# A change to a kernel

A Trainium2 kernel in raw Bass. Each change is traced through the code before it is run; then its result is given, and at the end why.

## The inputs

From the reference program:

~~~python
D_MODEL = 1024
BATCH = 1
SEQ = 256
DEPTH = 1
N_META = 16
D_MIX = D_MODEL
D_HYENA = D_MIX // 2
D_HGRN = D_MIX - D_HYENA
HYENA_ORDER = 2
SHORT_CONV = 3
FILTER_EMB = 33
FILTER_BANDS = (FILTER_EMB - 1) // 2
FILTER_HIDDEN = 64
DECAY_TARGET = 1e-2
FAST_DECAY_PCT = 0.3
SLOW_DECAY_PCT = 1.5
HGRN_HEAD_DIM = 128
HGRN_HEADS = D_HGRN // HGRN_HEAD_DIM
CHUNK = 64
N_GROUPS = 8
EXPERTS_PER_GROUP = 8
N_EXPERTS = N_GROUPS * EXPERTS_PER_GROUP
TOP_K = 2
D_EXPERT = D_MODEL // 2
MOE_BLOCK = 128
D_HYENA_PROJ = (HYENA_ORDER + 1) * D_HYENA
D_HGRN_PROJ = 5 * D_HGRN
D_IN_PROJ = D_HYENA_PROJ + D_HGRN_PROJ
EPS = 1e-6
DEPTH_2 = 2
N_MEM = 256
N_BRANCH = 5
BRANCH_WIDTH = D_MODEL // 2
N_HEADS = 4
HEAD_DIM = BRANCH_WIDTH // N_HEADS
SB_BLOCK = 128
GMLP_BLOCK = 128
GM_GROUPS = 4
CONV_WIDTH = 4
ROPE_BASE = 10000.0
_first_inputs = second_inputs
_narrow_inputs = second_inputs
_drawn_inputs = setup_inputs
def setup_inputs(seed=0):
    out = dict(first_inputs(seed))
    for name, value in second_inputs(seed + 1).items():
        if name != "x":
            out[name + "_2"] = value
    return out
def setup_inputs(seed=0):
    import zlib
    import numpy as np
    out = dict(_drawn_inputs(seed))
    spreads = {}
    factors = {'lb_bwd': 4.615,
     'b_fgate_2': 26.088,
     'hgrn_norm': 3.975,
     'filt_freq': 3.375,
     'hyena_norm': 2.772,
     'norm_ffn': 3.011}
    for name, (base, spread) in spreads.items():
        noise = np.random.default_rng([zlib.crc32(name.encode()), seed]).standard_normal(out[name].shape)
        drawn = base * np.exp(spread * noise) if base else spread * noise
        out[name] = jnp.asarray(drawn.astype(out[name].dtype))
    for name, factor in factors.items():
        out[name] = (out[name] * factor).astype(out[name].dtype)
    return out
~~~

## The kernel

This version passes the check below. Parts that the changes do not touch are left out, as marked.

~~~python
import math
from contextlib import ExitStack
import numpy as np
import concourse.bass as bass
from concourse import mybir
F32 = mybir.dt.float32
I32 = mybir.dt.int32
ALU = mybir.AluOpType
ACT = mybir.ActivationFunctionType
AX = mybir.AxisListType.X
P = 128
D = 1024
KD = D // P
SEQ = 256
META = 16
# ... lines 16 to 32 left out
LAYERS = 2
# ... lines 34 to 38 left out
PEELED = LAYERS * (NH + 2)
# ... lines 40 to 50 left out
LEAD, WOVEN, STRIPS, RAW = 8, 24, 32, 4
# ... lines 52 to 80 left out
def shape_constants():
# ... lines 82 to 84 left out
    c.add("ones", np.ones((P, P)))
# ... lines 86 to 163 left out
def layer_params(a, l):
    c = Pack()
    c.add("norm_pre", cols(a["norm_pre_2"][l]))
    c.add("norm_post", cols(a["norm_post_2"][l]))
# ... lines 168 to 173 left out
class Chain:
    def __init__(self, eng, sem):
        self.eng, self.sem, self.base, self.n = eng, sem, 0, 0
    def tick(self, ins):
        self.n += 1
        ins.then_inc(self.sem, 1)
    def link(self, ins):
        self.tick(ins)
        self.eng.wait_ge(self.sem, self.base + self.n)
# ... lines 183 to 200 left out
def norm_sum(pe, ones, squares, n, out, done):
    for k in range(n):
        last = pe.matmul(out, ones, squares[:, k, :], start=(k == 0), stop=(k == n - 1))
    last.then_inc(done, 1)
def norm_rstd(act, chain, out, total, width, eps, done):
    chain.link(act.activation(out, total, ACT.Ln, bias=eps, scale=1.0 / width))
    act.activation(out, out, ACT.Exp, scale=-0.5).then_inc(done, 1)
def build_program(nc, d, spot):
    with ExitStack() as ctx:
        named = {}
        def sem(name):
            if name not in named:
                named[name] = nc.alloc_semaphore(name)
            return named[name]
        ring = ctx.enter_context(nc.sbuf_tensor("ring", [P, RING, WSLOT], F32))
# ... lines 216 to 218 left out
        ps = ctx.enter_context(nc.psum_tensor("ps", [P, 8, 512], F32))
# ... lines 220 to 226 left out
        rstd = lay.take(T)
        w_param2 = sum(w for _, w in spot["layer"].values())
        param2 = lay.take(LAYERS * w_param2)
# ... lines 230 to 237 left out
        ident, ones, eps = C("ident"), C("ones"), C("eps")
# ... lines 239 to 289 left out
        for l in range(LAYERS):
# ... lines 291 to 354 left out
        ml_rows_out = nc.dram_tensor("ml_rows_out", (LAYERS, 4, 2 * SEQ), F32, kind="Internal").ap()
# ... lines 356 to 361 left out
        post_sq = lw.take(KD, SEQ)
        x_gain = merged
        assert lw.at <= (RING - RING2) * WSLOT
        post = y_all.rearrange("p a b c -> p (a b c)")[:, 0:KD * SEQ].rearrange("p (a b) -> p a b", b=SEQ)
        JEXP_AT = {"sb_z": (0, 1), "xa_z": (4, 1), "ml_z": (8, 1), "rt_z": (12, 2), "gm_z": (13, 2)}
        JEXPS = 20
        def P2(l, name, i=0, rows=P, row=0):
            at, w = spot["layer"][name]
            return param2[row:row + rows, l * w_param2 + at + i:l * w_param2 + at + i + 1]
        def LC(name):
            at, w = spot["late"][name]
            return late[:, at:at + w]
        def job_done(eng, j):
            eng.wait_ge(sem("job"), j + 1)
        def evacuated(eng, j):
            if j >= 0:
                eng.wait_ge(sem(f"job_out{j % 2}"), j // 2 + 1)
        w3_in = [nc.alloc_semaphore(f"w3_in{i}") for i in range(RING2)]
        def bank_of(name, j):
            return (4 if name == "gm_v" else 0) + j % 2
        def unit_evacuated(eng, plan, name):
            last = 1 if name in ON_TOKENS else 3
            if plan.step[name] == 1:
                evacuated(eng, plan.job(name, last - 1))
            evacuated(eng, plan.job(name, last))
        def unit_slot(u):
            return ring[:, SLOT2[u % RING2], :]
        def layer_unit(sp, u):
            width = 3072 if any(plan.merge_unit <= u < plan.out_unit for plan in plans) else WSLOT
            sp.dma_start(unit_slot(u)[:, 0:width], d["w_layers"][u, :, 0:width]).then_inc(w3_in[u % RING2], 16)
        def layers_sync(sp):
            for u in range(RING2, len(all_ends)):
                job_done(sp, all_ends[u - RING2] - 1)
                layer_unit(sp, u)
            out = d["out"].rearrange("(k p) t -> p k t", p=P)
            for k in range(0, KD, 2):
                sp.wait_ge(sem("x_out"), (LAYERS - 1) * KD + k + 2)
                sp.dma_start(out[:, k:k + 2, :], x_tok[:, k:k + 2, :]).then_inc(sem("out"), 16)
            sp.wait_ge(sem("out"), 16 * KD // 2)
        def layers_pe(pe):
            for plan in plans:
                l, job = plan.l, plan.job
                def w(name, per, k):
                    pe.wait_ge(sem(name), l * per + k)
                def unit_in(u):
                    pe.wait_ge(w3_in[u % RING2], 16 * (u // RING2 + 1))
                def strip(name, s, lhs=an):
                    u = plan.unit_at[name]
                    if s == 0:
                        unit_in(u)
                    t = unit_slot(u).rearrange("p (s k m) -> p s k m", s=4, k=KD)
                    j = job(name, s)
                    evacuated(pe, j - 2)
                    for k in range(KD):
                        if (name, s) == ("sb_q", 0):
                            w("pre_n", KD, k + 1)
                        last = pe.matmul(ps[:, j % 2, 0:SEQ], t[:, s, k, :], lhs[:, k, :], start=(k == 0), stop=(k == KD - 1))
                    last.then_inc(sem("job"), 1)
                def on_tokens(name, m, lhs=an):
                    u = plan.unit_at[name]
                    if m == 0:
                        unit_in(u)
                    t = unit_slot(u).rearrange("p (s k m) -> p s k m", s=4, k=KD)
                    j = job(name, m)
# ... lines 426 to 442 left out
                last = pe.matmul(ps[:, 3, 0:SEQ], ones, an[:, 0, :], start=True, stop=True)
                if l == 0:
                    last = pe.matmul(ps[:, 3, SEQ:2 * SEQ], ones, post_sq[:, 0, :], start=True, stop=True)
# ... lines 446 to 448 left out
                for m in range(2):
                    last = pe.matmul(ps[:, 2, m:m + 1], rstd[0:1, m * P:(m + 1) * P], ones[0:1, 0:1], start=True, stop=True)
# ... lines 451 to 475 left out
                for hd in range(NH):
# ... lines 477 to 482 left out
                    pe.matmul(bank[:, P:SEQ], ones, sb_sp[:, SEQ:3 * P], start=False, stop=True, skip_group_check=True).then_inc(sem("sr_ps"), 1)
# ... lines 484 to 546 left out
                for hd in range(NH):
# ... lines 548 to 554 left out
                    causal_sum(ps[:, 4 + hd % 2, SEQ:2 * SEQ], lambda kt: ones, ml_w[:, hd % 2, :]).then_inc(sem("mo_ps"), 1)
# ... lines 556 to 593 left out
                    evacuated(pe, j - 2)
                    for k in range(KD):
                        last = pe.matmul(ps[:, j % 2, 0:SEQ], t[:, k, :], an[:, k, :], start=(k == 0), stop=(k == KD - 1))
                    last.then_inc(sem("job"), 1)
                    if c == 0:
                        w(*{4: ("xa_y", NH, NH), 0: ("sb_y", NH, NH), 1: ("ml_y", 1, 1), 3: ("rt_y", 1, 1), 2: ("gm_y", 1, 1)}[n])
                    evacuated(pe, j - 1)
                    for k in range(4):
                        last = pe.matmul(ps[:, (j + 1) % 2, 0:SEQ], t[:, KD + k, :], y_all[:, n, k, :], start=(k == 0), stop=(k == 3))
                    last.then_inc(sem("job"), 1)
                    if p == 0:
                        head_var("rth", 2)
                w("merged", PAIRS, PAIRS - NBR)
                for i in range(KD):
                    u = plan.out_unit + i // 4
                    if i % 4 == 0:
                        unit_in(u)
                    t = unit_slot(u).rearrange("p (s k m) -> p s k m", s=4, k=KD)
                    j = plan.out_at + i
                    evacuated(pe, j - 2)
                    for k in range(KD):
                        if i == 0 and k == KD - 1:
                            w("merged", PAIRS, PAIRS)
                        last = pe.matmul(ps[:, j % 2, 0:SEQ], t[:, i % 4, k, :], merged[:, k, :], start=(k == 0), stop=(k == KD - 1))
                    last.then_inc(sem("job"), 1)
                w("post_sum", 1, 1)
                pe.matmul(ps[:, 2, 0:SEQ], ones, post_sq[:, 0, :], start=True, stop=True).then_inc(sem("ss_post"), 1)
        def layers_act(act):
            lc = Chain(act, sem("act_layer_chain"))
            act.preload_act_table_set(LN_EXP)
            link = lc.link
            for plan in plans:
                l, job = plan.l, plan.job
                def w(name, per, k):
                    act.wait_ge(sem(name), l * per + k)
                def take(name, i, dst, scale=None):
                    j = job(name, i)
                    job_done(act, j)
                    src = ps[:, j % 2, :] if name in ON_TOKENS else ps[:, j % 2, 0:SEQ]
                    if name == "sb_v":
                        scale = pre_col[:, i:i + 1]
                    ins = act.copy(dst, src) if scale is None else act.mul(dst, src, scale)
                    ins.then_inc(sem(f"job_out{j % 2}"), 1)
                def exp_neg(name, i):
                    j = job(name, i)
                    job_done(act, j)
                    act.activation(esig[:, j % 2, :], ps[:, j % 2, 0:SEQ], ACT.Exp, scale=-1.0).then_inc(sem("jexp"), 1)
                if l == 0:
                    for k in range(KD):
                        act.activation(an[:, k, :], x_tok[:, k, :], ACT.Square, scale=P1("norm_final", k)).then_inc(sem("sq_pre"), 1)
                        act.activation(post_sq[:, k, :], x_tok[:, k, :], ACT.Square).then_inc(sem("sq_last"), 1)
                else:
                    for k in range(KD):
                        act.wait_ge(sem("x_out"), (l - 1) * KD + k + 1)
                        act.mul(x_gain[:, k, :], x_tok[:, k, :], P2(l, "norm_pre", k)).then_inc(sem("x_gain"), 1)
                        act.activation(an[:, k, :], x_tok[:, k, :], ACT.Square).then_inc(sem("sq_pre"), 1)
                for dst, name in ((w_if, "w_if"), (gm_ws, "gm_ws")):
                    act.dma_start(xr(dst), d[name][l]).then_inc(sem("in_layer"), 16)
                act.dma_start(xr(gm_rows), d["gm_rows"][l].partition_broadcast(P)).then_inc(sem("in_rows"), 16)
                if l == 0:
                    act.dma_start(late, d["late"]).then_inc(sem("in_late"), 16)
                w("ss_pre", 1, 1)
                norm_rstd(act, lc, rstd[:, 0:SEQ], ps[:, 3, 0:SEQ], D, eps if l else C("eps_squared"), sem("pre_r"))
                if l == 0:
                    norm_rstd(act, lc, esig[:, 0, :], ps[:, 3, SEQ:2 * SEQ], D, eps, sem("final_r"))
                w("col_ps", 1, 1)
                act.copy(pre_col, ps[:, 2, 0:2]).then_inc(sem("pre_col"), 1)
                w("pre_col", 1, 1)
                for m in range(2):
                    j = job("gm_v", m)
                    job_done(act, j)
                    ins = act.activation(gm_v[:, m, :], ps[:, bank_of("gm_v", j), :], ACT.Gelu_apprx_tanh, scale=pre_col[:, m:m + 1])
                    ins.then_inc(sem(f"job_out{j % 2}"), 1)
                act.preload_act_table_set(LN_EXP)
                for i in range(2):
                    take("sb_v", i, sb_v[:, i, :])
                for i in range(4):
                    take("sb_q", i, sb_q[:, i, :], SCALE)
                w("gm_var", 1, 1)
                link(act.activation(gm_mv[:, :, 1], gm_mv[:, :, 1], ACT.Ln, bias=eps))
                act.activation(gm_mv[:, :, 1], gm_mv[:, :, 1], ACT.Exp, scale=-0.5).then_inc(sem("gm_r"), 1)
                for i in range(4):
                    take("sb_k", i, sb_k[:, i, :])
                def sb_softplus(hd):
                    w("sz_ps", NH, hd + 1)
                    act.copy(sb_z[:, hd % 2, :], ps[:, 2 + hd % 2, 0:3 * P]).then_inc(sem("sb_zc"), 1)
# ... lines 680 to 684 left out
                    act.activation(sb_sp, sb_sp, ACT.Ln, bias=ones[:, 0:1]).then_inc(sem("sb_ln"), 1)
# ... lines 686 to 704 left out
                for hd in range(NH):
                    take("ml_q", hd, wide[:, hd, 3:3 + SEQ])
                    w("xt_ps", NH, hd + 1)
                    act.copy(xr(xa_t[:, hd % 2]), ps[:, 4 + hd % 2, :]).then_inc(sem("xa_t"), 1)
# ... lines 709 to 715 left out
                link(act.activation(wide_flat, wide_flat, ACT.Ln, bias=ones[:, 0:1]))
# ... lines 717 to 720 left out
                act.activation(ml_g[0:4, 2, :], ml_g[0:4, 2, :], ACT.Ln, bias=ones[0:4, 0:1]).then_inc(sem("mg_l"), 1)
                take("ml_v", 1, ml_v[:, 1, :])
                for i in range(4):
                    j = job("ml_o", i)
                    job_done(act, j)
                    act.activation(ml_o[:, i, :], ps[:, j % 2, 0:SEQ], ACT.Exp, scale=-1.0).then_inc(sem(f"job_out{j % 2}"), 1)
# ... lines 727 to 735 left out
                act.copy(ml_col, ps[:, 3, 0:8]).then_inc(sem("ml_col"), 1)
# ... lines 737 to 760 left out
                head_rstd("mlh", 6)
                take("rt_v", 1, rt_v[:, 1, :])
                for i in range(4):
                    take("gm_u", i, gm_u[:, i, :])
                unit_evacuated(act, plan, "gm_u")
                act.activation(xr(gm_u), xr(gm_u), ACT.Gelu_apprx_tanh).then_inc(sem("gm_gelu"), 1)
                act.preload_act_table_set(LN_EXP)
                for hd in range(NH):
                    exp_neg("rt_z", hd)
                    exp_neg("gm_z", hd)
                    w("rt_h", NH, hd + 1)
                    act.activation(hn_sq[:, hd, :], rt_q[:, hd, :], ACT.Square).then_inc(sem("rth_sq"), 1)
                for p in range(PAIRS):
                    j = plan.merge_at + 2 * p
                    job_done(act, j)
                    if p >= 2:
                        w("merged", PAIRS, p - 1)
                    else:
                        evacuated(act, job("rt_z", NH - 1))
                        evacuated(act, job("gm_z", NH - 1))
                    act.activation(esig[:, p % 2, :], ps[:, j % 2, 0:SEQ], ACT.Exp, scale=-1.0).then_inc(sem(f"job_out{j % 2}"), 1)
                    if p == 1:
                        head_rstd("rth", 2)
                for i in range(KD):
                    j = plan.out_at + i
                    job_done(act, j)
                    act.activation(post_sq[:, i, :], ps[:, j % 2, 0:SEQ], ACT.Square).then_inc(sem("post_sq"), 1)
                    act.copy(post[:, i, :], ps[:, j % 2, 0:SEQ]).then_inc(sem(f"job_out{j % 2}"), 1)
                w("ss_post", 1, 1)
                norm_rstd(act, lc, rstd[:, 0:SEQ], ps[:, 2, 0:SEQ], D, eps, sem("post_r"))
        def layers_dve(dve):
            vc = Chain(dve, sem("dve_layer_chain"))
            link, tick = vc.link, vc.tick
            link(dve.tensor_scalar(mean_of, ones, 1.0 / P, None, ALU.mult))
            for plan in plans:
                l, job = plan.l, plan.job
                def w(name, per, k):
                    dve.wait_ge(sem(name), l * per + k)
                def gate(name, i, dst):
                    j = job(name, i)
                    at, step = JEXP_AT[name]
                    w("jexp", JEXPS, at + i * step + 1)
                    e = esig[:, j % 2, :]
                    link(dve.tensor_scalar(e, e, 1.0, None, ALU.add))
                    if name == "ml_z":
                        link(dve.scalar_tensor_tensor(e, ml_o[:, i, :], 1.0, e, ALU.add, ALU.mult))
                    link(dve.reciprocal(e, e))
                    if name == "gm_z":
                        link(dve.tensor_tensor(e, dst[:, i, :], e, ALU.mult))
                    dve.tensor_tensor(dst[:, i, :], ps[:, j % 2, 0:SEQ], e, ALU.mult).then_inc(sem(f"job_out{j % 2}"), 1)
                if l == 0:
                    for k in range(KD):
                        dve.tensor_scalar(x_gain[:, k, :], x_tok[:, k, :], P1("norm_final", k), P2(l, "norm_pre", k), ALU.mult, ALU.mult).then_inc(sem("x_gain"), 1)
                    dve.wait_ge(sem("sq_last"), 1)
                    for k in range(1, KD):
                        dve.wait_ge(sem("sq_last"), k + 1)
                        link(dve.tensor_tensor(post_sq[:, 0, :], post_sq[:, 0, :], post_sq[:, k, :], ALU.add))
                w("sq_pre", KD, 1)
                for k in range(1, KD):
                    w("sq_pre", KD, k + 1)
                    ins = dve.tensor_tensor(an[:, 0, :], an[:, 0, :], an[:, k, :], ALU.add)
# ... lines 822 to 825 left out
                if l == 0:
                    dve.scalar_tensor_tensor(an[:, 0, :], post_sq[:, 0, :], EPS, an[:, 0, :], ALU.mult, ALU.add).then_inc(sem("pre_sum"), 1)
                w("pre_r", 1, 1)
                for k in range(KD):
                    dve.tensor_tensor(an[:, k, :], x_gain[:, k, :], rstd[:, 0:SEQ], ALU.mult).then_inc(sem("pre_n"), 1)
                link(dve.tensor_scalar(keyneg, C("keymask"), BIG, -BIG, ALU.mult, ALU.add))
                if l == 0:
                    dve.wait_ge(sem("final_r"), 1)
                    for k in range(KD):
                        dve.scalar_tensor_tensor(x_tok[:, k, :], x_tok[:, k, :], P1("norm_final", k), esig[:, 0, :], ALU.mult, ALU.mult).then_inc(sem("x_kept"), 1)
# ... lines 836 to 840 left out
                tick(dve.memset(gm_st[:, :, 6:8], 0.0))
                tick(dve.bn_aggr(gm_mv[:, 0, :], gm_st[:, 0, 0:6]))
                dve.bn_aggr(gm_mv[:, 1, :], gm_st[:, 1, 0:6]).then_inc(sem("gm_var"), 1)
                w("in_layer", 32, 32)
                tick(dve.memset(gm_ws[CH:P, :, 0:CH], 0.0))
# ... lines 846 to 848 left out
                link(dve.tensor_tensor(gm_v, gm_v, gm_rows[:, 0, :].unsqueeze(1).to_broadcast([P, 2, HALF]), ALU.mult))
                dve.tensor_tensor(gm_v, gm_v, gm_rows[:, 1, :].unsqueeze(1).to_broadcast([P, 2, HALF]), ALU.add).then_inc(sem("gm_n"), 1)
                w("gm_ps", 1, 1)
                for g in range(4):
                    dve.tensor_tensor(y_all[:, 2, g, :].rearrange("p (n t) -> p n t", n=2), ps[:, 6 + g // 2, (g % 2) * SEQ:(g % 2 + 1) * SEQ].rearrange("p (n t) -> p n t", n=2),
                                      gm_rows[:, 2, g * P:(g + 1) * P].unsqueeze(1).to_broadcast([P, 2, P]), ALU.add).then_inc(sem("gm_mix"), 1)
# ... lines 855 to 879 left out
                def xa_share(hd):
# ... lines 881 to 884 left out
                    dve.tensor_tensor(p_, p_, sm.unsqueeze(2).to_broadcast([P, 2, SEQ]), ALU.mult).then_inc(sem("xa_p"), 1)
                def convolve(name, hd):
# ... lines 887 to 889 left out
                    link(dve.tensor_scalar(dst, wide[:, i, 0:SEQ], P2(l, tap, hd), None, ALU.mult))
                    for t in range(1, 4):
                        ins = dve.scalar_tensor_tensor(dst, wide[:, i, t:t + SEQ], P2(l, tap, 4 * t + hd), dst, ALU.mult, ALU.add)
# ... lines 893 to 915 left out
                tick(dve.tensor_tensor(xr(ml_q), xr(ml_q), wide_flat[:, 0:4 * SEQ], ALU.mult))
                link(dve.scalar_tensor_tensor(xr(ml_k), xr(ml_k), SCALE, wide_flat[:, 4 * SEQ:8 * SEQ], ALU.mult, ALU.mult))
                dve.nop().then_inc(sem("ml_qk"), 1)
                def centre_values(name, v, sums, done):
                    for m in range(2):
# ... lines 921 to 923 left out
                        dve.scalar_tensor_tensor(heads, sums[:, m, :].unsqueeze(2).to_broadcast([P, NH, HD]), -1.0 / HD, heads, ALU.mult, ALU.add).then_inc(sem(done), 1)
# ... lines 925 to 927 left out
                tick(dve.tensor_scalar(g0, ps[0:4, 2, 0:SEQ], P2(l, "b_i", rows=4), None, ALU.add))
                link(dve.tensor_scalar(g1, ps[FG:FG + 4, 2, 0:SEQ], P2(l, "b_f", rows=4, row=FG), None, ALU.add))
                tick(dve.tensor_tensor(g0, g0, ps[2 * FG:2 * FG + 4, 2, 0:SEQ], ALU.add))
# ... lines 931 to 937 left out
                tick(dve.tensor_scalar(ml_rows[0:4, 0:SEQ], g4, -1.0, None, ALU.mult))
# ... lines 939 to 973 left out
                for i in range(4):
                    t, qk = (v.rearrange("p (h t) -> p h t", t=SEQ)[:, 2 * i:2 * i + 2, :] for v in (xr(rt_turned), rt_qk))
                    tick(dve.tensor_tensor(t, t, rope[:, 0:1, :].to_broadcast([P, 2, SEQ]), ALU.mult))
                    link(dve.tensor_tensor(qk, qk, rope[:, 1:2, :].to_broadcast([P, 2, SEQ]), ALU.mult))
# ... lines 978 to 992 left out
                    w("ro_ps", NH, hd + 1)
                    dve.tensor_copy(rt_q[:, hd, :], ps[:, 4 + hd % 2, 0:SEQ]).then_inc(sem("rt_h"), 1)
                    gate("gm_z", hd, y_all[:, 2])
                w("rt_h", NH, NH)
                for p in range(PAIRS):
                    c, n = p // NBR, p % NBR
                    j = plan.merge_at + 2 * p
                    evacuated(dve, j)
                    e = esig[:, p % 2, :]
                    link(dve.tensor_scalar(e, e, 1.0, None, ALU.add))
                    link(dve.reciprocal(e, e))
                    job_done(dve, j + 1)
                    out = e if n else merged[:, c, :]
                    dve.tensor_tensor(out, ps[:, (j + 1) % 2, 0:SEQ], e, ALU.mult).then_inc(sem(f"job_out{(j + 1) % 2}"), 1)
                    evacuated(dve, j + 1)
                    if n:
                        dve.tensor_tensor(merged[:, c, :], merged[:, c, :], e, ALU.add).then_inc(sem("merged"), 1)
                    else:
                        dve.nop().then_inc(sem("merged"), 1)
                    w("merged", PAIRS, p + 1)
                    if p == 1:
                        head_scale(rt_q, "rth", y_all[:, 3], "rt_y")
                        w("gm_gelu", 1, 1)
                        evacuated(dve, job("gm_z", 2))
                        evacuated(dve, job("gm_z", 3))
                        dve.tensor_tensor(xr(y_all[:, 2]), xr(y_all[:, 2]), xr(gm_u), ALU.mult).then_inc(sem("gm_y"), 1)
                for i in range(1, KD):
                    w("post_sq", KD, i + 1)
                    ins = dve.tensor_tensor(post_sq[:, 0, :], post_sq[:, 0, :], post_sq[:, i, :], ALU.add)
                    if i < KD - 1:
                        link(ins)
                    else:
                        ins.then_inc(sem("post_sum"), 1)
                w("post_r", 1, 1)
                for k in range(0, KD, 2):
                    tick(dve.scalar_tensor_tensor(post[:, k, :], post[:, k, :], P2(l, "norm_post", k), rstd[:, 0:SEQ], ALU.mult, ALU.mult))
                    link(dve.scalar_tensor_tensor(post[:, k + 1, :], post[:, k + 1, :], P2(l, "norm_post", k + 1), rstd[:, 0:SEQ], ALU.mult, ALU.mult))
                    for i in (k, k + 1):
                        dve.tensor_tensor(x_tok[:, i, :], x_tok[:, i, :], post[:, i, :], ALU.add).then_inc(sem("x_out"), 1)
                w("x_out", KD, KD)
        spectra = m1.take(3, 4, HALF)
        assert m1.at <= SHARED_W, m1.at
        m4 = Layout(filt.rearrange("p a b c -> p (a b c)"))
        zt = m4.take(3, HALF)
        yf = m4.take(3, 2, HALF)
        prod = m4.take(2, HALF)
        assert m4.at <= 3 * 4 * HALF
        m5 = Layout(ring[:, RING - 3, :])
        f_rel, f_cum, f_q, f_kk = (m5.take(2, T) for _ in range(4))
        kd_t = m5.take(NCH - 1, P)
        sc_m = m5.take(2, T)
        states = m5.take(2, (NCH - 1) * P)
        decay = m5.take(2, NCH - 1)
        assert m5.at <= WSLOT
        vt = [m1.take(HALF) for _ in range(NCH - 1)] + [m4.take(HALF)]
        assert m1.at <= SHARED_W and m4.at <= 3 * 4 * HALF
        head_sq, hyena_sq = (spectra[:, i, 0:2, :].rearrange("p a b -> p (a b)").rearrange("p (a b) -> p a b", b=SEQ) for i in range(2))
        def strip_of(n):
            return 4 * UNIT_ORDER[n // 4] + n % 4
        def late_evacuated(eng, n):
            eng.wait_ge(sem("late_out"), n - WOVEN + 1 if n < WOVEN + 4 else 4 + 2 * (n - WOVEN - 3))
        e1 = Layout(arena, free_at)
        xn = e1.take(2, D)
        e1.take(2, NG + NE)
        pick = e1.take(2, NE)
        slot_of = e1.take(2, NE)
# ... lines 1059 to 1070 left out
        tok_col = rstd[:, SEQ:SEQ + 2]
# ... lines 1072 to 1077 left out
        x_tok = h[:, :, META:T]
# ... lines 1079 to 1091 left out
        def _(sp):
# ... lines 1093 to 1102 left out
            for u, unit in enumerate(UNIT_ORDER):
# ... lines 1104 to 1110 left out
                if u == 1:
                    sp.dma_start(const, d["const"]).then_inc(sem("in_const"), 16)
                    sp.dma_start(pos_i[:, :], d["positions"].partition_broadcast(P)).then_inc(sem("in_pos"), 16)
                    for l in range(LAYERS):
                        sp.dma_start(param2[:, l * w_param2:(l + 1) * w_param2], d["param2"][l]).then_inc(sem("in_param2"), 16)
                    sp.dma_start(four, d["fourier"]).then_inc(sem("in_four"), 16)
            def expert_unit(v, g, free):
                s = (v + 2) % RING
                sp.wait_ge(sem("unit_free"), free + v + 1)
# ... lines 1120 to 1149 left out
            for u in range(RING2):
                sp.wait_ge(sem("unit_free"), n_rounds * (NGRP * 12) + (SLOT2[u] - 2) % RING + 1)
                layer_unit(sp, u)
        @block.tensor
        def _(pe):
# ... lines 1155 to 1256 left out
                    last = pe.matmul(ps[:, BACK_BANK[c], 0:T], yf[:, 2, 0, c * P:(c + 1) * P], irest, start=False, stop=True)
                    last.then_inc(sem("conv_ps"), 1)
            for n in range(LEAD, WOVEN):
                strip(n)
                if n % 2:
                    conv_stage((n - LEAD) // 2)
            strip(WOVEN)
            for c in range(NCH):
                job_evacuated(pe, WOVEN - 2)
                job_evacuated(pe, WOVEN - 1)
                if c >= 2:
                    pe.wait_ge(sem("vt"), c - 1)
                for hd in range(NH):
                    last = pe.transpose(ps[0:CHH, 6 + c % 2, hd * P:(hd + 1) * P], hg[:, 12 + hd, c * CHH:(c + 1) * CHH], ident)
                last.then_inc(sem("vt_ps"), 1)
            def head_sum(hd):
                bank, half = HEAD_SUMS[hd]
                pe.wait_ge(sem("sq_head"), hd + 1)
                pe.matmul(ps[:, bank, half * SEQ:(half + 1) * SEQ], ones, head_sq[:, hd, :], start=True, stop=True).then_inc(sem("ss_head"), 1)
            def between(it, i):
                kind, n = BETWEEN[2 * it + i]
                if kind == "conv":
                    conv_stage(n)
                elif kind == "strip":
                    if n == 30:
                        pe.wait_ge(sem("rstd_head"), 2)
                    strip(n)
            def mixed(k):
                return conv[:, k, META:T] if k < 4 else hg[:, k - 4, META:T]
            for it in range(2 * NH):
                hd, bwd = it // 2, it % 2
                b = it % 2
                out = 1
                pe.wait_ge(sem("scan_in"), it + 1)
                if it >= 1:
                    pe.wait_ge(sem("scores"), it)
                    pe.wait_ge(sem("keys_t"), it)
                if it == 0:
                    pe.wait_ge(sem("vt"), NCH)
                for c in range(NCH):
                    last = pe.matmul(ps[0:CHH, 6, c * CHH:(c + 1) * CHH], f_kk[:, b, c * CHH:(c + 1) * CHH],
                                     f_q[:, b, c * CHH:(c + 1) * CHH], start=(c == 0), stop=(c == NCH - 1), skip_group_check=True)
                last.then_inc(sem("scores_ps"), 1)
                for i in range(NCH - 1):
                    c = i + bwd
                    last = pe.transpose(ps[0:CHH, 7, i * P:(i + 1) * P], f_kk[:, b, c * CHH:(c + 1) * CHH], ident)
                last.then_inc(sem("keys_ps"), 1)
                between(it, 0)
                pe.wait_ge(sem("keys_t"), it + 1)
                if it >= 1:
                    pe.wait_ge(sem("state"), it)
                for i in range(NCH - 1):
                    c = i + bwd
                    last = pe.matmul(ps[:, 0, i * P:(i + 1) * P], kd_t[0:CHH, i, :], vt[c][0:CHH, hd * P:(hd + 1) * P],
# ... lines 1311 to 1313 left out
                if it == 2 * NH - 1:
                    pe.wait_ge(sem("sq_hy"), 1)
                    norm_sum(pe, ones, hyena_sq, 4, ps[:, 2, 0:SEQ], sem("ss_hy"))
                    head_sum(2)
                    pe.wait_ge(sem("sq_mem"), 2)
                    for k in range(KD):
                        last = pe.matmul(ps[:, 7, 0:SEQ], ones, mem_sq[k // 4][:, k % 4, :], start=(k == 0), stop=(k == KD - 1))
                    last.then_inc(sem("ss_mem"), 1)
                pe.wait_ge(sem("scores"), it + 1)
                pe.wait_ge(sem("state"), it + 1)
                if hd >= 1 and not bwd:
                    pe.wait_ge(sem("head"), hd)
                for c in range(NCH):
                    last = pe.matmul(ps[:, out, c * CHH:(c + 1) * CHH], vt[c][0:CHH, hd * P:(hd + 1) * P],
                                     sc_m[0:CHH, b, c * CHH:(c + 1) * CHH], start=(c == 0 and not bwd), stop=False, skip_group_check=True)
                    if c != (NCH - 1 if bwd else 0):
                        i = c if bwd else c - 1
                        last = pe.matmul(ps[:, out, c * CHH:(c + 1) * CHH], states[:, b, i * P:(i + 1) * P],
                                         f_q[:, b, c * CHH:(c + 1) * CHH], start=False, stop=False, skip_group_check=True)
                last.then_inc(sem("scan_ps"), 1)
                if it == 5:
                    late_evacuated(pe, 29)
                    head_sum(0)
                    head_sum(1)
            w_out = [weights(STRIPS + n) for n in range(KD)]
            pe.wait_ge(sem("mixed_hy"), 4)
            pe.wait_ge(sem("mixed_hg"), NH - 1)
            for n in range(4):
                for k in range(KD - 1):
                    pe.matmul(ps[:, 4 + n // 2, n % 2 * SEQ:(n % 2 + 1) * SEQ], w_out[n][:, k, :], mixed(k),
                              start=(k == 0 and n % 2 == 0), stop=False, skip_group_check=True)
                if n == 0:
                    head_sum(NH - 1)
            pe.wait_ge(sem("mixed_hg"), NH)
            pe.sem_inc(sem("unit_free"), 4)
            for n in range(4):
                pe.matmul(ps[:, 4 + n // 2, n % 2 * SEQ:(n % 2 + 1) * SEQ], w_out[n][:, KD - 1, :], mixed(KD - 1),
                          start=False, stop=(n % 2 == 1), skip_group_check=True).then_inc(sem("strip"), 1)
            def route(c):
                pe.wait_ge(sem("gained"), c + 1)
                for tt in range(2):
                    last = pe.matmul(ps[:, 2, tt * (NG + NE):(tt + 1) * (NG + NE)], an[:, c, tt * P:(tt + 1) * P], router[:, c, :],
                                     start=(c == 0 and tt == 0), stop=(c == KD - 1), skip_group_check=True)
                if c == KD - 1:
                    last.then_inc(sem("logits_ps"), 1)
                for tt in range(2):
                    last = pe.transpose(ps[:, (3, 6, 4, 5)[c // 4 * 2 + tt], c % 4 * P:(c % 4 + 1) * P], an[:, c, tt * P:(tt + 1) * P], ident)
                    if c % 4 == 3:
                        last.then_inc(sem("xn_ps"), 1)
                pe.wait_ge(sem("sq_ffn"), c + 1)
                for tt in range(2):
                    last = pe.matmul(ps[:, 7, tt:tt + 1], out_sq[:, c, tt * P:(tt + 1) * P], ones[:, 0:1],
                                     start=(c == 0 and tt == 0), stop=(c == KD - 1), skip_group_check=True)
                if c == KD - 1:
                    last.then_inc(sem("ss_ffn"), 1)
            for n in range(4, KD):
                if n >= 6:
                    job_evacuated(pe, WOVEN + n - 2)
                for k in range(KD):
                    last = pe.matmul(ps[:, n % 2, 0:SEQ], w_out[n][:, k, :], mixed(k), start=(k == 0), stop=(k == KD - 1))
                last.then_inc(sem("strip"), 1)
# ... lines 1375 to 1381 left out
                if n == 7:
                    for c in range(5, KD):
                        route(c)
                    pe.sem_inc(sem("unit_free"), 2)
# ... lines 1386 to 1388 left out
            pe.matmul(ps[:, 7, NE:2 * NE], ones, chosen[:, 0, :], start=True, stop=False)
            pe.matmul(ps[:, 7, NE:2 * NE], C("before"), chosen[:, 1, :], start=False, stop=True)
            pe.matmul(ps[:, 7, 2 * NE:3 * NE], ones, chosen[:, 0, :], start=True, stop=False)
            pe.matmul(ps[:, 7, 2 * NE:3 * NE], ones, chosen[:, 1, :], start=False, stop=True).then_inc(sem("slots_ps"), 1)
# ... lines 1393 to 1398 left out
            def expert_group(it, mem_job=None):
# ... lines 1400 to 1415 left out
                for v in range(8):
# ... lines 1417 to 1425 left out
                    last.then_inc(sem("unit_free"), 1)
# ... lines 1427 to 1446 left out
                for v in range(8, 12):
# ... lines 1448 to 1457 left out
                    last.then_inc(sem("unit_free"), 1)
# ... lines 1459 to 1466 left out
        def _(act):
# ... lines 1468 to 1474 left out
            norm_rstd(act, ac, rstd, ps[:, 3, 0:T], D, eps_early, sem("rstd_mix"))
# ... lines 1476 to 1490 left out
            for n in range(RAW, WOVEN + 1):
# ... lines 1492 to 1497 left out
                if n == LEAD:
                    for i in range(10):
                        o, ft, part = i // 5, i % 5 // 2, i % 5 % 2
                        act.wait_ge(sem("spectrum_ps"), i + 1)
                        act.copy(spectra[:, ft, 2 * o + part, :], ps[:, 4 + i % 4, :]).then_inc(sem("spectrum"), 1)
# ... lines 1503 to 1508 left out
                if n == WOVEN:
                    act.wait_ge(sem("convolved"), 5)
                    act.copy(padded[:, j % 4, 1:T + 1], ps[:, 3, 0:T]).then_inc(sem("late_out"), 1)
                elif j < HY:
                    act.wait_ge(sem("convolved"), j - 3)
                    act.copy(padded[:, j % 4, 1:T + 1], strip_at(n)).then_inc(sem(f"strip_out{n % 2}"), 1)
                elif 24 <= j < 28:
                    act.copy(hg[:, j - HY, :], strip_at(n)).then_inc(sem(f"strip_out{n % 2}"), 1)
                else:
                    act.activation(sig[:, n % 2, :], strip_at(n), ACT.Exp, scale=-1.0).then_inc(sem("strip_exp"), 1)
            for c in range(NCH):
                act.wait_ge(sem("vt_ps"), c + 1)
                act.copy(vt[c][0:CHH, :], ps[0:CHH, 6 + c % 2, :]).then_inc(sem("vt"), 1)
# ... lines 1522 to 1528 left out
            def between(it, i):
# ... lines 1530 to 1534 left out
                if j < HY:
                    act.wait_ge(sem("convolved"), j - 3)
                    act.copy(padded[:, j % 4, 1:T + 1], ps[:, 3, 0:T]).then_inc(sem("late_out"), 1)
                else:
# ... lines 1539 to 1541 left out
                    act.activation(sig[:, c % 2, :], ps[:, 3, 0:T], ACT.Exp, scale=-1.0).then_inc(sem("late_out"), 1)
                    act.copy(hg[:, 16 + c, :], ps[:, 3, 0:T]).then_inc(sem("late_out"), 1)
            act.wait_ge(sem("strip_out0"), WOVEN // 2)
            act.wait_ge(sem("strip_out1"), WOVEN // 2)
            for it in range(2 * NH):
# ... lines 1547 to 1551 left out
                act.copy(xr(kd_t[0:CHH]), ps[0:CHH, 7, 0:(NCH - 1) * P]).then_inc(sem("keys_t"), 1)
# ... lines 1553 to 1573 left out
            norm_rstd(act, ac, rstd[:, 0:SEQ], ps[:, 2, 0:SEQ], HALF, eps, sem("rstd_hy"))
# ... lines 1575 to 1581 left out
            for c in range(KD):
                for k in range(2 * c - 8, 2 * c - 6) if c >= 4 else ():
                    act.wait_ge(sem("mem_hat"), c - 3)
                    act.activation(mem_t0[:, k, :], mem_first[:, k, :], ACT.Copy, scale=P2(0, "mem_norm", k)).then_inc(sem("mem_t0"), 1)
                job_evacuated(act, WOVEN + c)
                act.activation(out_sq[:, c, :], x_tok[:, c, :], ACT.Square).then_inc(sem("sq_ffn"), 1)
# ... lines 1588 to 1598 left out
            for k in range(KD):
                act.activation(an[:, k, :], mem_first[:, k, :], ACT.Copy, scale=P2(1, "mem_norm", k)).then_inc(sem("mem_t1"), 1)
            def expert_group(it, mem_job=None):
                act.wait_ge(sem("back_ps"), it + 1)
                act.copy(back, ps[:, 7, 0:SEQ]).then_inc(sem("back"), 1)
                act.wait_ge(sem("unit_free"), it * 12 + 6 + 4)
                act.activation(gate_e, ps[:, 0, :], ACT.Exp, scale=-1.0).then_inc(sem("gate_exp"), 1)
                if mem_job is not None:
                    act.wait_ge(sem("mem_ps"), mem_job + 1)
                    l, n = mem_job // (NH + 2), mem_job % (NH + 2)
                    if n < NH:
                        act.copy((mem_k0, mem_k1)[l][:, n, :], ps[:, 6, 0:SEQ]).then_inc(sem("mem_kv"), 1)
                    else:
                        act.copy((mem_v0, mem_v1)[l][:, n - NH, :], ps[:, 6, :]).then_inc(sem("mem_kv"), 1)
                act.wait_ge(sem("mid_ps"), it + 1)
                act.copy(xr(mid_t), ps[:, 6, :]).then_inc(sem("mid_t"), 1)
# ... lines 1615 to 1621 left out
        def _(dve):
            vc = Chain(dve, sem("dve_chain"))
            link, tick = vc.link, vc.tick
# ... lines 1625 to 1648 left out
            def take_raw(j):
                dve.wait_ge(sem("strip"), j + 1)
                dve.tensor_tensor(padded[:, j, 1:T + 1], strip_at(j), rstd, ALU.mult).then_inc(sem(f"strip_out{j % 2}"), 1)
            tick(dve.memset(ones_early, 1.0))
# ... lines 1653 to 1658 left out
            for k in range(1, KD):
                dve.wait_ge(sem("squares"), k + 1)
                ins = dve.tensor_tensor(sum_sq, a[:, 0, :] if k == 1 else sum_sq, a[:, k, :], ALU.add)
# ... lines 1662 to 1671 left out
            for k in range(KD):
                dve.tensor_tensor(a[:, k, :], gained[:, k, :], rstd, ALU.mult).then_inc(sem("normed_mix"), 1)
# ... lines 1674 to 1715 left out
            tick(dve.tensor_scalar(lb[:, :, 1, :], lb[:, :, 0, :], -1.0, 1.0, ALU.mult, ALU.add))
            link(dve.tensor_scalar(lb[:, :, 2, :], lb[:, :, 0, :], -1.0, None, ALU.add))
            dve.wait_ge(sem("filt_ps"), 12)
            def conv_stage(n):
# ... lines 1720 to 1724 left out
                elif k < 4:
# ... lines 1726 to 1740 left out
                    tick(dve.tensor_tensor(yc, uc, kc, ALU.mult))
                    tick(dve.tensor_tensor(t1, us, ks, ALU.mult))
                    tick(dve.tensor_tensor(ys, uc, ks, ALU.mult))
                    link(dve.tensor_tensor(t2, us, kc, ALU.mult))
                    tick(dve.tensor_tensor(yc, yc, t1, ALU.subtract))
# ... lines 1746 to 1766 left out
            def decays(it):
# ... lines 1768 to 1776 left out
                link(dve.tensor_tensor(r3, c3, c3[:, :, mid_at:mid_at + 1].to_broadcast([P, NCH, CHH]), ALU.subtract))
                from_chunk, to_chunk = (slice(1, NCH), slice(0, NCH - 1)) if bwd else (slice(0, NCH - 1), slice(1, NCH))
                dve.tensor_tensor(decay[:, b, :], r3[:, from_chunk, end_at], c3[:, to_chunk, mid_at], ALU.add).then_inc(sem("cum"), 1)
            def scan_inputs(it):
                hd, bwd, b = it // 2, it % 2, it % 2
                dve.wait_ge(sem("scan_exp"), 3 * it + 3)
                tick(dve.scalar_tensor_tensor(f_q[:, b, :], hg[:, hd, :], lb[:, bwd, 2, hd:hd + 1], f_q[:, b, :], ALU.mult, ALU.mult))
# ... lines 1784 to 1816 left out
            for it in range(2 * NH):
                b = it % 2
                dve.wait_ge(sem("scores_ps"), it + 1)
                mask = C("anticausal" if it % 2 else "causal", CHH).unsqueeze(1).to_broadcast([CHH, NCH, CHH])
# ... lines 1821 to 1851 left out
            for c in range(4):
                dve.scalar_tensor_tensor(conv[:, c, META:T], conv[:, c, META:T], P1("hyena_norm", c), rstd[:, 0:SEQ], ALU.mult, ALU.mult).then_inc(sem("mixed_hy"), 1)
# ... lines 1854 to 1856 left out
            for c in range(KD):
                dve.wait_ge(sem("strip"), STRIPS + ((c | 1) if c < 4 else c) + 1)
# ... lines 1859 to 1861 left out
                dve.tensor_scalar(an[:, c, :], x_tok[:, c, :], P1("norm_ffn", c), None, ALU.mult).then_inc(sem("gained"), 1)
                if c == 3:
                    dve.wait_ge(sem("rstd_mem"), 1)
                    dve.wait_ge(sem("in_mem"), 16)
                    dve.wait_ge(sem("in_param2"), 16 * LAYERS)
                if 3 <= c < 7:
                    m = mem_first[:, 2 * c - 6:2 * c - 4, :]
                    dve.tensor_tensor(m, m, hn_mem.unsqueeze(1).to_broadcast([P, 2, SEQ]), ALU.mult).then_inc(sem("mem_hat"), 1)
            def sm(i, n=8):
                return small[:, 2 * i:2 * i + 2, 0:n]
            def bc(v, n):
                return v.to_broadcast([P, 2, n])
# ... lines 1874 to 1877 left out
            eight = C("eight").unsqueeze(1).to_broadcast([P, 2, 8])
# ... lines 1879 to 1887 left out
            link(dve.tensor_tensor(pick.rearrange("p t (g e) -> p t g e", g=NG), le.rearrange("p t (g e) -> p t g e", g=NG),
                                   g_hot.unsqueeze(3).to_broadcast([P, 2, NG, EPG]), ALU.mult))
            for tt in range(2):
                (link if tt else tick)(dve.tensor_reduce(e_sel[:, tt, :], pick[:, tt, :].rearrange("p (g e) -> p e g", g=NG), AX, ALU.add))
# ... lines 1892 to 1899 left out
            def spread(out, per_expert):
                for tt in range(2):
                    ins = dve.tensor_tensor(out[:, tt, :].rearrange("p (g e) -> p g e", g=NG), g_hot[:, tt, :].unsqueeze(2).to_broadcast([P, NG, EPG]),
                                            per_expert[:, tt, :].unsqueeze(1).to_broadcast([P, NG, EPG]), ALU.mult)
                    (link if tt else tick)(ins)
# ... lines 1905 to 1910 left out
            slots = C("slots").unsqueeze(1).to_broadcast([P, GRP, CAP])
            def hot(tt):
                return onehot[:, tt, :].rearrange("p (e s) -> p e s", e=GRP)
            def of_group(v, tt, g):
                return v[:, tt, bass.ds(g * GRP, GRP)].unsqueeze(2).to_broadcast([P, GRP, CAP])
            tick(dve.tensor_reduce(first[:, 0, :], ps[:, 7, 2 * NE:3 * NE], AX, ALU.max))
            for tt in range(2):
                (link if tt else tick)(dve.tensor_tensor(hot(tt), slots, of_group(slot_of, tt, 0), ALU.is_equal))
# ... lines 1919 to 1929 left out
            for tt in range(2):
                ins = dve.tensor_tensor(weighted[:, tt, :].rearrange("p (e s) -> p e s", e=GRP), hot(tt), of_group(pick, tt, 0), ALU.mult)
# ... lines 1932 to 1939 left out
            with dve.Fori(0, n_rounds) as r:
                with dve.Fori(0, NGRP) as g:
# ... lines 1942 to 1947 left out
                    for tt in range(2):
                        mc.tick(dve.scalar_tensor_tensor(hot(tt), slots, C("turn")[:, bass.ds(g, 1)], of_group(slot_of, tt, following), ALU.add, ALU.is_equal))
                    dve.wait_ge(mc.sem, mc.base + mc.n)
                    dve.wait_ge(sem("back_ps"), it + 1)
                    for tt in range(2):
                        ins = dve.tensor_tensor(weighted[:, tt, :].rearrange("p (e s) -> p e s", e=GRP), hot(tt), of_group(pick, tt, following), ALU.mult)
# ... lines 1954 to 1959 left out
                    dve.wait_ge(sem("unit_free"), it * 12 + 6 + 8)
                    dve.tensor_tensor(mid, gate_e, ps[:, 1, :], ALU.mult).then_inc(sem("mid"), 1)
                    dve.wait_ge(sem("back"), it + 1)
                    def add_quarter(q):
                        dve.wait_ge(sem("scatter_ps"), it * 4 + q + 1)
                        dve.tensor_tensor(x_tok[:, 2 * q:2 * q + 2, :], x_tok[:, 2 * q:2 * q + 2, :], ps[:, 4 + q, :].rearrange("p (k t) -> p k t", k=2),
                                          ALU.add).then_inc(sem("scattered"), 1)
                    for q in range(4):
                        dve.wait_ge(sem("unit_free"), it * 12 + 6 + 9 + q)
# ... lines 1969 to 2007 left out
def layout(a):
# ... lines 2009 to 2021 left out
    params = [layer_params(a, l) for l in range(LAYERS)]
# ... lines 2023 to 2033 left out
    for l in range(LAYERS):
# ... lines 2035 to 2052 left out
    w_if = np.zeros((LAYERS, D, 2 * FG), np.float32)
    w_if[:, :, 0:4], w_if[:, :, FG:FG + 4] = a["w_in_2"][:, :, gates:gates + 4], a["w_in_2"][:, :, gates + 4:gates + 8]
    out["w_if"] = w_if.reshape(LAYERS, KD, P, 2 * FG).transpose(0, 2, 1, 3).reshape(LAYERS, P, -1)
    out["gm_ws"] = a["gm_ws_2"].transpose(0, 3, 1, 2).reshape(LAYERS, P, -1)
    out["gm_rows"] = np.stack([a["gm_ln_g_2"], a["gm_ln_b_2"], a["gm_bs_2"].reshape(LAYERS, HALF)], axis=1).reshape(LAYERS, -1)
# ... lines 2058 to 2072 left out
~~~

## The check

Each version is built for the chip and then run in the instruction-level simulator with its race detector on. The run must end, and the outputs must be finite and agree with the reference within bounds. A version can fail by a data race, a semaphore race, a deadlock, NaN or inf, wrong values, a read of memory that it has not written, or a refusal by the build. The simulator fills memory that was never written with NaN and refuses most reads of bytes that still belong to an earlier tile. The race detector takes semaphore waits and drains, with what follows from them, as order. Queue order serves between TensorE's matmuls and transposes, except in the row-tile case below; on another engine it does not order a compute instruction's write after an earlier compute instruction's read, whatever the distance. It also counts as data races, when nothing orders them, two engines on one PSUM bank and 32-partition quadrant, reads included; two matmuls from different row tiles of one tiling mode into one bank and quadrant; and two Pool instructions in which different Q7 cores both read or both write the same 16 partitions, the cores being counted from each operand's start partition. A wait on an engine's compute instruction covers its earlier compute instructions. Most reads of SBUF or PSUM bytes last written under another tensor's name are refused, padding included.

## Change 1, to the kernel above

~~~diff
--- before.py
+++ after.py
@@ -1281,6 +1281,8 @@
                     if n == 30:
                         pe.wait_ge(sem("rstd_head"), 2)
                     strip(n)
+                    if n == STRIPS - 1:
+                        pe.sem_inc(sem("unit_free"), 1)
             def mixed(k):
                 return conv[:, k, META:T] if k < 4 else hg[:, k - 4, META:T]
             for it in range(2 * NH):
@@ -1345,7 +1347,7 @@
                 if n == 0:
                     head_sum(NH - 1)
             pe.wait_ge(sem("mixed_hg"), NH)
-            pe.sem_inc(sem("unit_free"), 4)
+            pe.sem_inc(sem("unit_free"), 3)
             for n in range(4):
                 pe.matmul(ps[:, 4 + n // 2, n % 2 * SEQ:(n % 2 + 1) * SEQ], w_out[n][:, KD - 1, :], mixed(KD - 1),
                           start=False, stop=(n % 2 == 1), skip_group_check=True).then_inc(sem("strip"), 1)
~~~

### Trace

1. Hunk 1, PE `between(it, i)`: after `strip(n)`, when `n == STRIPS - 1` (31), a standalone `pe.sem_inc(sem("unit_free"), 1)`. It touches that semaphore and, through its waiters, a slot of `ring`. Hunk 2: the standalone increment after `pe.wait_ge(sem("mixed_hg"), NH)` goes from 4 to 3. No shape, bank or tile name changes.

2. Count. Before: 4, then 2 after the n == 7 `route` calls, giving 6. After: 1 + 3 + 2 = 6, if strip 31 occurs once in `BETWEEN`. That table is left out, but strips 25 to 31 are not issued by the printed direct calls, which stop at `strip(WOVEN)`, so they belong there. Later thresholds such as `it * 12 + 6 + 4`, `it * 12 + 6 + 8` and `it * 12 + 6 + 9 + q` still sit on a base of 6. No threshold goes unmet.

3. Which wait opens early? `expert_unit` has `s = (v + 2) % RING` and `sp.wait_ge(sem("unit_free"), free + v + 1)`. With free = 0, v = 0 needs 1 and targets slot 2; v = 1 needs 2 and targets slot 3; v = 3 needs 4 and targets slot 5. RING is left out. Twelve units per group, a base of 6, and the final wait `(SLOT2[u] - 2) % RING + 1` all fit RING = 6. Only slot 2 is released early. Slot 3 (`m5 = Layout(ring[:, RING - 3, :])`, holding `f_q`, `f_kk`, `kd_t`, `states`) still waits for the second increment, behind `mixed_hg` = NH, so the scan scratch stays protected.

4. Does slot 2 hold the output weights? In the passing code the 4 increments precede the k = KD - 1 matmuls from `w_out[0..3]`, and `w_out[4..7]` are read later still. Those units cannot lie in slots 2 to 5; they fit slots 0 and 1, released by the last 2. The early write does not strike them.

5. What does slot 2 hold at strip 31? The slot expression in the unit loader is left out. Strips 28 to 31 form position 7 of `UNIT_ORDER`, since `strip_of` divides by 4. With `w_out` in slots 0 and 1 and `m5` in slot 3, position 7 can lie in slot 2, and the placement of the release at exactly `STRIPS - 1` fits that. This is inferred, not printed.

6. Is the increment after strip 31 has finished reading? The body of this `strip` is omitted; comparable code ends in `last.then_inc(...)`, attached to the matmul. The new `pe.sem_inc` is a separate semaphore instruction, and no printed wait lies between `strip(n)` and it. The Trainium skill, PSUM page, says a sequencer-only increment waits for prior engine instructions to be dispatched, not completed, and can fire with a matmul in flight; an increment on the matmul itself or on a drain is the completion signal.

7. How did the old sites avoid this? At the first, `mixed_hg` = NH depends on the scan results and on `head_sum(NH - 1)`, so strip 31 had long been consumed. At the second, `route(7)` waits for `gained` 8 and `sq_ffn` 8, and the DVE reaches `gained` 8 only after `strip` reaches STRIPS + 8; those are completions of the last `w_out` matmuls. Both sites had a completion wait first. The new site keeps none.

8. Follow the schedule. PE dispatches the strip 31 matmuls over k = 0..7, the sequencer raises `unit_free` from 0 to 1, and SP may pass its v = 0 wait and issue the DMA into slot 2. The weight reads of strip 31 are not ordered before that write. DMA latency may keep the values right, but it supplies no semaphore edge. PE queue order covers only other TensorE instructions.

9. Could the wait on the increment cover earlier PE instructions? The check says a wait on an engine's compute instruction covers its earlier compute instructions. If a standalone increment counts as such, step 8 closes. The skill's description of sequencer instructions speaks against it, which leaves real doubt.

10. Other sides. `unit_free` is raised on PE alone in the printed lines, in queue order, and the v = 1 wait for 2 still cannot pass before the later 3. No new operand, NaN source or allocation appears. The ranking puts the unordered weight read against the expert DMA first. The forecast is a data race on ring slot 2, resting on the inferred slot and on a dispatch-time increment.

Verdict before the run: it fails with a data race (chance of passing: 36 in 100).

### Result

The version failed with a data race.

~~~text
RaceCondition: Single-core race (core 0)
WRITE(ring) without proper synchronization with prior op READ(ring) which is PE instruction #568, but this WRITE is only synchronized with PE instructions through #553. The current op is SDMA packets on HWDGE queue of SP (qSPDynamicHW) engines 0,1,2,3,4,5,6,7,8,9,10,11,12,13,14,15 (#26 on engine 0).
Prior Instruction I-1132 :  PE Matmult wait:S[late_out]>=10 out=[dt.float32@ps_set+1536:[[4096, 128], [1, 272]]] in=[dt.float32@arena_set+3926:[[28300, 128], [1, 272]], dt.float32@ring_set+11264:[[24576, 128], [1, 128]]] start_tensor_calc=True stop_tensor_calc=False tile_size=(128, 128) tile_position=(0, 0) 
Current Instruction I-86 :  SP DMACopy wait:S[unit_free]>=1 out=[dt.float32@ring_set+8192:[[24576, 128], [1, 4096]]] in=[dt.float32@in_w_experts_set:[[4096, 128], [1, 4096]]] queue=qSPDynamicHW mode=Copy oob_is_err=True cce_op=AluOpType.bypass single_packet=False ant_dge_precooked=True  update:S[w2_in2]+=16
~~~

## Trying a fix

Steps 6 to 8 found it. I-86 is the SP write after `unit_free` >= 1, from ring column 8192, slot 2. PE #568 (I-1132) reads column 11264, in its fourth strip: likely strip 31, k = 0. Order reaches only #553. The added increment needs a completed-strip wait before it, keeping the early release.

~~~diff
--- before.py
+++ after.py
@@ -1283,4 +1283,5 @@
                     strip(n)
                     if n == STRIPS - 1:
+                        pe.wait_ge(sem("strip"), STRIPS)
                         pe.sem_inc(sem("unit_free"), 1)
             def mixed(k):
~~~

The DVE waits for output strip c at `STRIPS + c + 1` or beyond, so `strip` should reach 32 on the last matmul of strip 31, and the wait then covers every earlier PE read. `unit_free` still totals 6. The risk is a left-out strip body that counts otherwise, which could deadlock, or another reader of slot 2 that the first message hid. Both look unlikely, since strips appear in numeric order in `late_evacuated`. Chance of passing: 86 in 100.

The patched version passed the check.

The run confirms that the added wait orders strip 31's weight reads before the early release, and that `strip` reaches 32 there without deadlock; the patched version was not run on a chip. It cures the fault and keeps slot 2's early release. The PE now issues no later work until strip 31 completes. That `strip` counts every strip and that strip 31 comes last were inferred from left-out lines.

## Why change 1 failed

The message shows a matmul's weight read left unordered before a DMA write that waited for the standalone increment. The rule behind it is on the Trainium skill's PSUM page: such an increment waits for dispatch, not completion. Before the change, the release stood after `pe.wait_ge(sem("mixed_hg"), NH)`, which by inference passes only after results downstream of strip 31; the lines that raise `mixed_hg` are left out.

A chip could be harmed too: the weights could be overwritten while being read. Whether the timing lets it happen was not run.

The trace in hindsight. The forecast was right, by the real cause. Steps 6 and 8 decided it, and they hold.

Step 5 rested on the left-out slot expression, and step 3 inferred RING = 6. The message settles both: the row of 24576 elements over 4096 gives 6, and the read lies in slot 2. Step 9's doubt is settled against coverage: the standalone increment did not cover the matmuls before it, and in the patched version a completion wait ahead of the same increment was enough. Step 7's account of `mixed_hg` rested on left-out increments, and step 4's slots for `w_out` remain inferred. The patched version's pass showed no second fault.

To carry over. When a buffer release by a standalone `sem_inc` is moved earlier, check that a wait or a drain proving the engine's last reader of the buffer complete still precedes it, or attach the increment to that reader; an unchanged total of increments does not show this.
